# A change to a kernel

A Trainium2 kernel in raw Bass. Each change is traced through the code before it is run; then its result is given, and at the end why.

## The inputs

From the reference program:

~~~python
D_MODEL = 1024
BATCH = 1
SEQ = 512
DEPTH = 2
HEAD_DIM = 64
ROT_DIM = HEAD_DIM // 4
ROPE_THETA = 500000.0
A_HEADS = (D_MODEL // 2) // (2 * HEAD_DIM)
B_HEADS = (D_MODEL // 2) // HEAD_DIM
KV_LORA = D_MODEL // 4
IDX_HEADS = 4
IDX_DIM = 64
TOPK_MAX = 256
QBLOCK = 128
C_WIDTH = D_MODEL // 2
CONV_W = 3
POOL_WINDOWS = (2, 4, 8, 16)
POOL_WIDTH = D_MODEL // 2
POOL_GROUP = POOL_WIDTH // len(POOL_WINDOWS)
MEM_LEN = 256
X_HEADS = 4
X_HEAD_DIM = D_MODEL // 8
D_FF = 4 * D_MODEL
EPS = 1e-6
N_EVEN = (DEPTH + 1) // 2
N_ODD = DEPTH // 2
EVEN_SPLITS = (A_HEADS * 2 * HEAD_DIM, A_HEADS * 2 * HEAD_DIM, A_HEADS * 2 * HEAD_DIM,
               B_HEADS * HEAD_DIM, KV_LORA, IDX_HEADS * IDX_DIM, IDX_DIM, IDX_HEADS)
EVEN_IN = sum(EVEN_SPLITS)
ODD_SPLITS = (C_WIDTH, C_WIDTH, C_WIDTH, POOL_WIDTH)
ODD_IN = sum(ODD_SPLITS)
DEPTH_2 = 1
MIX_WIDTH = D_MODEL
MLSTM_WIDTH = MIX_WIDTH // 2
ATTN_WIDTH = MIX_WIDTH - MLSTM_WIDTH
MLSTM_HEADS = 4
MLSTM_QKV_BLOCK = 4
def setup_inputs(seed=0):
    out = dict(first_inputs(seed))
    for name, value in second_inputs(seed + 1).items():
        if name != "x":
            out[name + "_2"] = value
    return out
def setup_inputs(seed=0):
    import zlib
    import numpy as np
    out = dict(_drawn_inputs(seed))
    spreads = {}
    factors = {'g_xattn': 8.0,
     'g_mem': 5.953,
     'gq_x': 8.0,
     'gk_x': 8.0,
     'g_kv_b': 5.274,
     'gq_b': 8.0,
     'gk_b': 7.635,
     'g_kidx': 3.253,
     'pool_scale': 3.425,
     'b_ada_2': 6.75,
     'norm1_g_2': 8.0,
     'conv_b_2': 8.0,
     'b_igate_2': 171.256,
     'b_fgate_2': 3.873,
     'mlstm_norm_g_2': 64.0,
     'mlstm_skip_2': 8.0,
     'q_norm_g_2': 8.0,
     'k_norm_g_2': 8.0,
     'rel_bias_2': 8.0,
     'norm2_g_2': 8.0,
     'b_router_2': 22.88}
    for name, (base, spread) in spreads.items():
        noise = np.random.default_rng([zlib.crc32(name.encode()), seed]).standard_normal(out[name].shape)
        drawn = base * np.exp(spread * noise) if base else spread * noise
        out[name] = jnp.asarray(drawn.astype(out[name].dtype))
    for name, factor in factors.items():
        out[name] = (out[name] * factor).astype(out[name].dtype)
    return out
~~~

## The kernel

This version passes the check below. Parts that the changes do not touch are left out, as marked.

~~~python
from contextlib import ExitStack
import numpy as np
import concourse.bass as bass
from concourse import mybir
F32 = mybir.dt.float32
I32 = mybir.dt.int32
ACT = mybir.ActivationFunctionType
ALU = mybir.AluOpType
AX = mybir.AxisListType
P = 128
SEQ = 512
NT = SEQ // P
D = 1024
KD = D // P
BANK = 512
# ... lines 16 to 21 left out
EXPERTS = 16
CAP = 64
FE = 2048
class Counter:
    def __init__(self, g, name):
        self.g, self.name, self.base = g, name, g.totals.setdefault(name, 0)
        self.sem = g.sems[name] if name in g.sems else g.sems.setdefault(name, g.sem(name))
    def up(self):
        self.g.totals[self.name] += 1
        return self.sem
    def at(self, n):
        return self.sem, self.base + n
    def total(self):
        return self.sem, self.g.totals[self.name]
class Program:
    def __init__(self, nc, t, ctx):
# ... lines 38 to 41 left out
        self.tiles_done = self.sem("tiles_done")
# ... lines 43 to 47 left out
        self.dve_sem = self.sem("dve_chain")
# ... lines 49 to 51 left out
        self.psum = ctx.enter_context(nc.psum_tensor("banks", [P, 8, BANK], F32))
# ... lines 53 to 56 left out
    def counter(self, name):
        return Counter(self, name)
    def vlink(self, ins):
        self.dve_n += 1
        ins.then_inc(self.dve_sem, 1)
        self.nc.vector.wait_ge(self.dve_sem, self.dve_n)
# ... lines 63 to 74 left out
    def prefetch(self, sp, consumed):
        while self.issued < min(consumed + RING, len(self.groups)):
            g = self.issued
            if g >= RING:
                sp.wait_ge(self.tiles_done, self.done_at[g - RING])
# ... lines 80 to 87 left out
    def add(w, c0, c1, k0=0, k1=None):
# ... lines 89 to 133 left out
def row_scales(g):
    v = g.nc.vector
    total, mean, tmp = (g.row_stats[:, i, :] for i in range(3))
# ... lines 137 to 140 left out
def add_and_turn(g, act, gain, arrived, made):
    nc = g.nc
    first, kc = g.taken, g.groups[g.taken][1]
    base = []
# ... lines 145 to 149 left out
    with ExitStack() as ctx:
        square = g.sb(f"x_square{first}", [P, D], ctx=ctx)
# ... lines 152 to 156 left out
        def _(pe):
# ... lines 158 to 166 left out
            for b in range(2):
# ... lines 168 to 170 left out
                for m in range(NT):
# ... lines 172 to 178 left out
                    mm.then_inc(g.tiles_done, 1)
# ... lines 180 to 183 left out
        def _(dve):
# ... lines 185 to 192 left out
            for b in range(2):
                for m in range(NT):
                    dve.wait_ge(g.tiles_done, base[b] + m + 1)
# ... lines 196 to 201 left out
        def _(act_eng):
            def squares(t):
                act_eng.wait_ge(*added.at(NT + t + 1))
                g.alink(nc.scalar.activation(square[:], g.x[:, t, :], ACT.Square,
                                             accum_out=g.row_stats[:, 0, t:t + 1]))
# ... lines 207 to 220 left out
class Folded:
# ... lines 222 to 225 left out
    def __init__(self, g, act, per, sums, entry, order=None):
        self.g, self.act, self.per, self.sums = g, act, per, sums
        self.entry, self.order = entry, order or range(per)
        self.first, self.n, self.base = g.taken, 2 * per, g.tiles
# ... lines 230 to 247 left out
        bank = self.g.psum[:, self.BANK_OF[name], :]
# ... lines 249 to 252 left out
    def early(self, pe, j):
# ... lines 254 to 269 left out
        self.product(j, "s4", self.sums[:, j % 2, 3], self.quarter(j, 1, 1)).then_inc(self.early_done.up(), 1)
    def late(self, pe, j, names):
        s = self.sums[:, j % 2]
        for name in names:
# ... lines 274 to 284 left out
            else:
                pe.wait_ge(*self.mixed.at(4 * j + 4))
                self.product(j, name, self.rows(j, 1, 1), self.quarter(j, 1, 0)).then_inc(self.g.tiles_done, 1)
    def sum_rows(self, dve, j):
        v, s = self.g.nc.vector, self.sums[:, j % 2]
        self.entry["dve"](dve, j)
        if j >= 2:
            dve.wait_ge(self.g.tiles_done, self.base + j - 1)
# ... lines 293 to 310 left out
    def add(self, dve, p, names, scale=None):
        g, last = self.g, self.per * (p + 1) - 1
        for name in names:
            if name in self.EARLY:
                dve.wait_ge(*self.early_done.at(3 * last + self.EARLY.index(name) + 1))
            elif name == "a22":
                dve.wait_ge(g.tiles_done, self.base + last + 1)
# ... lines 318 to 332 left out
def fold_and_turn(g, act, gain, per, entry, scale=None, order=None):
    nc = g.nc
    turned, moved_v, moved_a = (g.counter(s) for s in ("x_turned", "x_moved_v", "x_moved_a"))
    at = g.taken
    with ExitStack() as ctx:
        square = g.sb(f"x_square{at}", [P, D], ctx=ctx)
# ... lines 339 to 401 left out
        def _(act_eng):
            def squares(t):
                act_eng.wait_ge(*fold.ready(t))
                g.alink(nc.scalar.activation(square[:], g.x[:, t, :], ACT.Square,
                                             accum_out=g.row_stats[:, 0, t:t + 1]))
# ... lines 407 to 421 left out
def attend_steps(g, name, steps, probs, keyed, scale, lag, entry, rows=None, beside=None):
    nc = g.nc
    S, B = len(steps), 4
# ... lines 425 to 452 left out
        at = 0 if step["apart"] else (s - ops[op_of[s]][0]) * P
        return (keyed[op_of[s] % 2][:, e, 0:n, at:at + P],
                g.psum[:, 4 + e, 0:step["nk"]].rearrange("p (j q) -> p j q", q=P))
    with ExitStack() as ctx:
        st = g.sb(name + "_stats", [P, 8, 4, 2], ctx=ctx)
        if rows:
# ... lines 459 to 461 left out
            total, mean, rstd = (small[:, i, :] for i in range(3))
# ... lines 463 to 629 left out
        def _(act):
            def exponent(s):
                step = steps[s]
                act.wait_ge(*s_peak.at(s + 1))
                for e in range(2):
                    p = place(s)[:, e, 0:step["nk"]]
                    ins = nc.scalar.activation(p, p, ACT.Exp, bias=st[:, s % 8, 1, e:e + 1], scale=-1.0,
                                               accum_out=st[:, s % 8, 2, e:e + 1])
# ... lines 638 to 646 left out
            def square(v):
# ... lines 648 to 651 left out
                nc.scalar.activation(gains[:, 0:P], steps[v]["out"], ACT.Square,
                                     accum_out=total[:, 4 * i + h:4 * i + h + 1]).then_inc(s_squared.up(), 1)
# ... lines 654 to 681 left out
    g.hT = g.sb("hT", [P, KD, SEQ])
# ... lines 683 to 693 left out
    at = 0
# ... lines 695 to 699 left out
def opening(g, keys, kw, cq, spare):
# ... lines 701 to 704 left out
    key_square, square = spare["ka"], spare["qa"].rearrange("p (r n) -> p r n", r=2)
# ... lines 706 to 731 left out
    base, first = g.tiles, g.taken
# ... lines 733 to 736 left out
    with ExitStack() as ctx:
# ... lines 738 to 748 left out
        both = g.sb("key_gains", [P, 2, P], ctx=ctx)
# ... lines 750 to 795 left out
        def _(pe):
# ... lines 797 to 802 left out
            for u, (kind, i, j) in enumerate(units):
# ... lines 804 to 853 left out
                mm.then_inc(g.tiles_done if u in projected else turned.up(), 1)
        def wait_source(eng, u):
            if u in projected:
                eng.wait_ge(g.tiles_done, base + projected.index(u) + 1)
# ... lines 858 to 860 left out
        def _(dve):
# ... lines 862 to 932 left out
            total, mean, rstd, tmp = (kst[:, i, :] for i in range(4))
# ... lines 934 to 947 left out
        def _(act):
# ... lines 949 to 982 left out
            nc.scalar.activation(square[:, 0, :], mem[:, 0, :], ACT.Square,
                                 accum_out=mst[:, 0, 0:1]).then_inc(mem_squared.up(), 1)
# ... lines 985 to 996 left out
            for i in range(NT):
                ins = nc.scalar.activation(square[:, 0, :], g.x[:, i, :], ACT.Square,
                                           accum_out=g.row_stats[:, 0, i:i + 1])
# ... lines 1000 to 1007 left out
            nc.scalar.activation(key_square, flat(krow), ACT.Square).then_inc(key_squared.up(), 1)
# ... lines 1009 to 1011 left out
def turn_pairs(g, x, scratch):
    v, h = g.nc.vector, x.shape[2]
    n = NT * h * 8
    tmp = [scratch[:, i * n:(i + 1) * n].rearrange("p (t h d) -> p t h d", t=NT, d=8) for i in range(4)]
# ... lines 1016 to 1027 left out
def cross_attention(g, l, kT, v):
    nc = g.nc
    first = g.taken
    base = g.tiles
# ... lines 1032 to 1035 left out
    q_moved, squared, summed, sums_read, scored, peaked = (g.counter(n) for n in (
# ... lines 1037 to 1039 left out
    with ExitStack() as ctx:
# ... lines 1041 to 1045 left out
        mean, tmp, rq, top, neg, total, inv = (st[:, i] for i in range(7))
# ... lines 1047 to 1054 left out
        def _(pe):
            w = g.slot(first, KD, BANK)
            def queries(h):
                if h >= 2:
                    pe.wait_ge(*squared.at(h - 1))
# ... lines 1060 to 1064 left out
                mm.then_inc(g.tiles_done, 1)
            def sums(h):
                pe.wait_ge(*squared.at(h + 1))
# ... lines 1068 to 1073 left out
            def scores(h):
# ... lines 1075 to 1077 left out
                if h == 3:
                    pe.wait_ge(*squared.at(4))
# ... lines 1080 to 1197 left out
        def _(act):
            def take(h):
                act.wait_ge(g.tiles_done, base + h + 1)
                nc.scalar.activation(qT[:, h, :], g.psum[:, h % 2, :], ACT.Copy).then_inc(q_moved.up(), 1)
                if h >= 2:
                    act.wait_ge(*summed.at(h - 1))
                nc.scalar.activation(sq[:, h % 2, :], g.psum[:, h % 2, :], ACT.Square).then_inc(squared.up(), 1)
            def exponents(h):
# ... lines 1206 to 1208 left out
                for i in range(NT):
                    nc.scalar.activation(probs[:, h % 2, i, :],
                                         g.psum[:, score_bank(h) + i // 2, (i % 2) * MEM:(i % 2) * MEM + MEM],
                                         ACT.Exp, bias=neg[:, h, i:i + 1], scale=rq[:, h, i:i + 1],
                                         accum_out=total[:, h, i:i + 1]).then_inc(exped.up(), 1)
# ... lines 1214 to 1238 left out
def up_folded(g, u, t1, t2, t4, beside=None):
    nc = g.nc
    first, base, n = g.taken, g.tiles, FF // BANK
# ... lines 1242 to 1250 left out
    opened, built, squared = (g.counter(s) for s in ("x_added", "x_turned", "x_moved_a"))
    half = SEQ // 2
# ... lines 1253 to 1267 left out
    def _(pe):
# ... lines 1269 to 1288 left out
        def later(b):
            for name in late:
# ... lines 1291 to 1300 left out
                else:
                    pe.wait_ge(*mixed.at(4 * b + 4))
                    product(name, quarter(b, 1, 0), b22).then_inc(g.tiles_done, 1)
# ... lines 1304 to 1311 left out
    def _(dve):
# ... lines 1313 to 1326 left out
        for b in range(n + 1):
# ... lines 1328 to 1349 left out
            if b:
# ... lines 1351 to 1363 left out
                dve.wait_ge(g.tiles_done, base + b)
# ... lines 1365 to 1367 left out
    def _(act):
        def square(c):
            g.alink(nc.scalar.activation(c, c, ACT.Relu))
            nc.scalar.activation(c, c, ACT.Square).then_inc(squared.up(), 1)
# ... lines 1372 to 1399 left out
    def down_pe(pe, j, name):
        if name == "a11" and j <= n:
            pe.wait_ge(*(rows_squared(j) if j < n else squared.at(4 * n)))
# ... lines 1403 to 1408 left out
    def down_dve(dve, j):
        if j <= n:
            dve.wait_ge(*(rows_squared(j) if j < n else squared.at(4 * n)))
# ... lines 1412 to 1423 left out
def index_select(g, dve, relued, read, wi, bias, scratch, small, topk=P):
# ... lines 1425 to 1465 left out
def even_inputs(g, ctx, rows, cq, kw, bias, QTa, KTa, QTb, KTb):
# ... lines 1467 to 1484 left out
    base, first = g.tiles, g.taken
# ... lines 1486 to 1490 left out
    done, index_squared, normed, read, squared, reduced, headed = (g.counter(n) for n in (
# ... lines 1492 to 1501 left out
    def wait_done(eng, un):
        if un[0] in order:
            eng.wait_ge(g.tiles_done, base + projected.index(un) + 1)
# ... lines 1505 to 1511 left out
    def _(pe):
        for n, (name, m) in enumerate(units):
# ... lines 1514 to 1518 left out
            if name in order:
# ... lines 1520 to 1528 left out
                mm.then_inc(g.tiles_done, 1)
# ... lines 1530 to 1548 left out
    def _(dve):
        v = nc.vector
        total, mean, rstd, tmp = (ist[:, i, :] for i in range(4))
# ... lines 1552 to 1556 left out
        def head_norm(name, gain):
            total, mean, rstd, tmp = (nst[:, i, :] for i in range(4))
            x = heads(rows[name][:], 64)
            dve.wait_ge(*squared.at(("kb", "qa", "ka", "qb").index(name) + 1))
# ... lines 1561 to 1574 left out
        g.vlink(v.tensor_scalar(mean[:, 0:4], total[:, 0:4], ROOT / 256, ROOT * EPS, ALU.mult, ALU.add))
        g.vlink(v.tensor_scalar(mean[:, 4:8], total[:, 4:8], ROOT / 64, ROOT * EPS, ALU.mult, ALU.add))
        rsqrt(g, rstd, mean, tmp)
# ... lines 1578 to 1589 left out
        index_select(g, dve, relued, read, wi, bias, scratch, small)
# ... lines 1591 to 1598 left out
    def _(act):
        def square(name):
            nc.scalar.activation(squares[name], flat(rows[name][:]), ACT.Square).then_inc(squared.up(), 1)
# ... lines 1602 to 1605 left out
        nc.scalar.activation(va[:, 0:1024].rearrange("p (t d) -> p t d", t=NT), cq[:, :, 0:256],
                             ACT.Square).then_inc(index_squared.up(), 1)
        nc.scalar.activation(va[:, 1024:1280].rearrange("p (t d) -> p t d", t=NT), kw[:, :, 0:64],
                             ACT.Square).then_inc(index_squared.up(), 1)
        for n, (name, m) in enumerate(units):
# ... lines 1611 to 1628 left out
            if (name, m) == ("vb", NT - 1):
                act.wait_ge(*free["a"].at(nth[n]))
                square("kb")
                act.wait_ge(*normed.at(3))
                square("qa")
            if (name, m) == ("qb", 0):
                act.wait_ge(*reduced.at(1))
                square("ka")
            if (name, m) == ("Tkb", 3):
                act.wait_ge(*free["a"].at(nth[n]))
                act.wait_ge(*reduced.at(3))
                square("qb")
def even_mixer(g, keys):
    nc = g.nc
    with ExitStack() as ctx:
        va, vb, qb, kb = (g.sb("e_" + n, [P, NT, BANK], ctx=ctx) for n in ("va", "vb", "qb", "kb"))
        bias = g.sb("e_bias", [P, 1152], ctx=ctx)
        QTb, KTb = g.sb("e_QTb", [P, 4, SEQ], ctx=ctx), g.sb("e_KTb", [P, 4, SEQ], ctx=ctx)
        QTa, KTa = g.hT[:, 0:4, :], g.hT[:, 4:8, :]
        with ExitStack() as c2:
# ... lines 1649 to 1652 left out
            even_inputs(g, c2, dict(qa=qa, ka=ka, va=va, qb=qb, kb=kb, vb=vb), cq, kw, bias, QTa, KTa, QTb, KTb)
        with ExitStack() as c2:
# ... lines 1655 to 1661 left out
            steps = [dict(apart=True, opens=True, nk=(i + 1) * P,
                          q=[QTa[64 * c:64 * c + 64, h, i * P:i * P + P] for c in range(2)],
                          k=[KTa[64 * c:64 * c + 64, h, 0:(i + 1) * P] for c in range(2)], bias=[causal(i)] * 2,
                          v=[va[:, j, h * P:h * P + P] for j in range(i + 1)],
                          out=ya[:, i, h * P:h * P + P]) for h in range(4) for i in range(NT)]
            steps += [dict(apart=False, opens=i % 2 == 0, nk=(i + 1) * P,
                           q=[QTb[64 * e:64 * e + 64, h, i * P:i * P + P] for e in range(2)],
                           k=[KTb[64 * e:64 * e + 64, h, 0:(i + 1) * P] for e in range(2)],
                           bias=[causal(0) if i == 0 else bias[:, offs[i]:offs[i] + (i + 1) * P]] * 2,
                           v=[[vb[:, j, (2 * h + e) * 64:(2 * h + e) * 64 + 64] for j in range(i + 1)] for e in range(2)],
                           **{"from": [0] * i + [P]},
                           out=g.hT[:, 4 + h, (i - 1) * P:(i + 1) * P]) for h in range(4) for i in range(NT)]
# ... lines 1674 to 1676 left out
            def first_of_fold(pe):
                pe.wait_ge(g.landed[fold_at % RING], 16 * (fold_at // RING + 1))
                g.nc.tensor.matmul(g.psum[:, 0, :], g.hT[:, 0, 0:P], g.slot(fold_at, 4, D)[:, 0, 0:BANK], start=True,
                                   stop=False)
            attend_steps(g, "e_att", steps, probs, keyed, 64 ** -0.5, 3,
                         inputs_moved, rows=dict(x=ya, gain=g.gain["g_sub_a"], factor=0.8, out=g.hT[:, 0:4, :],
# ... lines 1683 to 1693 left out
        fold_and_turn(g, g.hT, col(g, "g_xattn", 0), KD // 4, dict(pe=mixed_pe, dve=mixed_dve, ahead=1))
def odd_mixer(g):
    nc, t = g.nc, g.t
    base, first, half = g.tiles, g.taken, SEQ // 2
# ... lines 1698 to 1708 left out
    opened, built, scaled, convolved, written, joined = (g.counter(s) for s in (
        "x_added", "x_turned", "x_moved_v", "probs", "freed_a", "joined"))
# ... lines 1711 to 1714 left out
    b11, b12, b21, b22 = (g.hT[:, 4 * c:4 * c + 4, a * half:a * half + half] for c in range(2) for a in range(2))
    with ExitStack() as ctx:
        yT = g.sb("o_yT", [P, KD, SEQ], ctx=ctx)
        with ExitStack() as c2:
            t1, t2, t4 = (g.sb(f"o_tokens{i}", [P, 4, half], ctx=c2)[:] for i in range(3))
            u, z, cv, sm, hc = (g.sb("o_" + n, [P, NT, SEQ], ctx=c2) for n in ("u", "z", "conv", "sums", "hc"))
# ... lines 1721 to 1749 left out
            def _(pe):
# ... lines 1751 to 1776 left out
                def later(b):
                    for name in late:
# ... lines 1779 to 1788 left out
                        else:
                            pe.wait_ge(*mixed.at(4 * b + 4))
                            seven(name, quarter(b, 1, 0), b22).then_inc(g.tiles_done, 1)
# ... lines 1792 to 1810 left out
            def _(dve):
# ... lines 1812 to 1859 left out
                def close(b):
                    dve.wait_ge(g.tiles_done, base + b + 1)
# ... lines 1862 to 1972 left out
    half, exact = 16, 8
# ... lines 1974 to 2028 left out
def second_inputs(g, u, mod, aq, head_sums, square, diag, st, sums, turned_parts, entry):
# ... lines 2030 to 2032 left out
    fold = Folded(g, u, per, sums, entry)
# ... lines 2034 to 2041 left out
    squared, scaled, turned, moved_v, moved_a, aq_squared, aq_read, aq_moved = (g.counter(n) for n in (
        "squared", "scaled", "turned", "moved_v", "moved_a", "aq_squared", "aq_read", "aq_moved"))
    parts = (0, 1, 3, 4)
    rows = [(2, 0), (2, 1), (5, 0), (5, 1)]
    total, mean, rstd, tmp = (st[:, i, :] for i in range(4))
# ... lines 2047 to 2054 left out
    def _(pe):
# ... lines 2056 to 2074 left out
        def queries(m):
# ... lines 2076 to 2082 left out
            for k in range(KD):
                mm = nc.tensor.matmul(g.psum[:, 3 + m, :], g.hT[:, k, m * P:m * P + P], w[:, k, :], start=(k == 0),
                                      stop=(k == KD - 1))
            mm.then_inc(g.tiles_done, 1)
# ... lines 2087 to 2115 left out
    def _(dve):
        v = nc.vector
        def norm(t):
            dve.wait_ge(*squared.at(t + 2))
            two = slice(t, t + 2)
            g.vlink(v.tensor_scalar(mean[:, two], total[:, two], ROOT / D, ROOT * EPS, ALU.mult, ALU.add))
            rsqrt(g, rstd[:, two], mean[:, two], tmp[:, two])
            for i in (t, t + 1):
                v.tensor_scalar(diag[:, i, :], g.ident[:], rstd[:, i:i + 1], None, ALU.mult).then_inc(scaled.up(), 1)
        def move(t, bank):
            dve.wait_ge(*turned.at(2 * t + 1))
            for k in range(4):
                ins = v.tensor_scalar(g.hT[:, k, t * P:t * P + P], g.psum[:, bank, k * P:k * P + P],
                                      g.modc[:, 1, k:k + 1], g.modc[:, 0, k:k + 1], ALU.mult, ALU.add)
            ins.then_inc(moved_v.up(), 1)
        def sum_part(i):
            if i == 0:
                v.tensor_reduce(select, g.ident[:].rearrange("p (q c) -> p c q", q=4), AX.X, ALU.add)
            g.vlink(v.transpose(square, mod[:, parts[i] * D:(parts[i] + 1) * D]))
            v.tensor_reduce(part_sums[:, i, :], square.rearrange("p (b r) -> p b r", r=32), AX.X, ALU.add).then_inc(
# ... lines 2136 to 2175 left out
        for m in range(NT):
            dve.wait_ge(*aq_squared.at(m + 1))
            v.tensor_reduce(head_sums[:, 0, 8 * m:8 * m + 8],
                            square[:, (m % 2) * BANK:(m % 2) * BANK + BANK].rearrange("p (h d) -> p h d", d=64),
                            AX.X, ALU.add).then_inc(aq_read.up(), 1)
    @block.scalar
    def _(act):
# ... lines 2183 to 2185 left out
        def squares(t):
            act.wait_ge(*fold.ready(t))
            if t:
                act.wait_ge(*squared.at(t))
            nc.scalar.activation(square, g.x[:, t, :], ACT.Square, accum_out=total[:, t:t + 1]).then_inc(
                squared.up(), 1)
        def move(t, half, bank):
            act.wait_ge(*turned.at(2 * t + half + 1))
            for k in range(4):
                ka = 4 * half + k
                ins = nc.scalar.activation(g.hT[:, ka, t * P:t * P + P], g.psum[:, bank, k * P:k * P + P],
                                           ACT.Identity, bias=g.modc[:, 0, ka:ka + 1], scale=g.modc[:, 1, ka:ka + 1])
# ... lines 2198 to 2208 left out
        act.wait_ge(*squared.at(NT))
        for m in range(NT):
            act.wait_ge(g.tiles_done, aq_base + m + 1)
            if m >= 2:
                act.wait_ge(*aq_read.at(m - 1))
            nc.scalar.activation(square[:, (m % 2) * BANK:(m % 2) * BANK + BANK], g.psum[:, 3 + m, :],
                                 ACT.Square).then_inc(aq_squared.up(), 1)
            nc.scalar.activation(aq[:, m, :], g.psum[:, 3 + m, :], ACT.Copy).then_inc(aq_moved.up(), 1)
    return aq_moved
def mixed_inputs(g, arena, part, skip, oT, xcT, aq, ak, av, qkT, hr, head_sums, bias, bias_landed, aq_moved):
# ... lines 2219 to 2229 left out
    banks = [7, 4, 0, 1, 2, 3, 7, 4, 7, 7, 7, 7]
# ... lines 2231 to 2238 left out
    base = {}
    for name in ("xm", "o", "ak", "av"):
        base[name] = g.tiles
# ... lines 2242 to 2252 left out
        g.counter(n) for n in ("scores", "diff", "exp", "weighted", "masked", "num", "finished", "filled",
                                       "f_squared", "f_read", "h_squared", "h_read"))
    turned, moved, gain_made, h_scaled, skip_gated = (
        g.counter(n) for n in ("headed", "normed", "gain_made", "exped", "rooted"))
# ... lines 2257 to 2266 left out
    def _(sp):
        sp.wait_ge(g.tiles_done, down_done)
# ... lines 2269 to 2278 left out
        for h in range(8):
# ... lines 2280 to 2282 left out
            sp.dma_start(bias[:, h, :], src).then_inc(bias_landed[min(h // 2, 2)], 16)
# ... lines 2284 to 2309 left out
    def _(pe):
# ... lines 2311 to 2314 left out
        def across(name, ws, m, bank):
            for k in range(KD):
                mm = nc.tensor.matmul(g.psum[:, bank, :], ws[:, k, m * P:m * P + P], g.hT[:, k, :], start=(k == 0),
                                      stop=(k == KD - 1))
            mm.then_inc(g.tiles_done, 1)
# ... lines 2320 to 2354 left out
        for k in range(KD):
            mm = nc.tensor.matmul(g.psum[:, 4, :], wp[:, k, :], g.hT[:, k, :], start=(k == 0), stop=(k == KD - 1))
# ... lines 2357 to 2377 left out
        for n, (h, d) in enumerate(scan):
# ... lines 2379 to 2395 left out
            for k in range(KD):
                mm = nc.tensor.matmul(g.psum[:, 7, :], g.hT[:, k, m * P:m * P + P], ws[:, k, :], start=(k == 0),
                                      stop=(k == KD - 1))
            mm.then_inc(g.tiles_done, 1)
# ... lines 2400 to 2429 left out
    def _(dve):
# ... lines 2431 to 2456 left out
        total, mean, rstd, tmp = (head_sums[:, i, :] for i in range(4))
        def scales():
            g.vlink(v.tensor_scalar(mean, total, ROOT / 64, ROOT * EPS, ALU.mult, ALU.add))
            rsqrt(g, rstd, mean, tmp)
# ... lines 2461 to 2480 left out
        at = g.psum[:, 4, 0:256].rearrange("p (t d x) -> p t d x", d=2, x=32)[:, :, :, 0:4]
# ... lines 2482 to 2501 left out
        def finish(n):
# ... lines 2503 to 2506 left out
            sums = numbers(P, P + 1, n)[:, :, :, 0]
            low, inv = (den[:, i, :].rearrange("p (b t) -> p b t", b=2) for i in range(2))
            en = enT[:, :, d, h].rearrange("p (b t) -> p b t", b=2)
            g.vlink(v.scalar_tensor_tensor(low, sums, -1.0, en, ALU.mult, ALU.max))
            g.vlink(v.tensor_tensor(low, sums, low, ALU.max))
# ... lines 2512 to 2555 left out
    def _(act):
        def take_xm(m):
            act.wait_ge(g.tiles_done, base["xm"] + m + 1)
            nc.scalar.activation(xmT[:, m, :], g.psum[:, m, :], ACT.Copy).then_inc(xm_moved.up(), 1)
        def silu(m):
            act.wait_ge(*summed.at(m + 1))
            b = COLS["conv_b_2"] + m
            nc.scalar.activation(xcT[:, m, :], xcT[:, m, :], ACT.Silu, bias=g.cols[:, b:b + 1]).then_inc(
# ... lines 2564 to 2571 left out
        def take_o(m, bank):
            act.wait_ge(g.tiles_done, base["o"] + m + 1)
# ... lines 2574 to 2584 left out
        nc.scalar.activation(eg, eg, ACT.Ln, bias=1.0).then_inc(lned.up(), 1)
# ... lines 2586 to 2612 left out
        for n, (h, d) in enumerate(scan):
# ... lines 2614 to 2617 left out
            if n % 2 and n > 2:
# ... lines 2619 to 2621 left out
                nc.scalar.activation(hr_square, hr[:, :, (n // 2 - 1) * P:(n // 2) * P], ACT.Square).then_inc(
                    h_squared.up(), 1)
            name, m = ("ak", n) if n < NT else ("av", n - NT)
            act.wait_ge(g.tiles_done, base[name] + m + 1)
            if name == "ak":
                if m:
                    act.wait_ge(*f_read.at(m))
                nc.scalar.activation(ak_square, g.psum[:, 7, :], ACT.Square).then_inc(f_squared.up(), 1)
# ... lines 2630 to 2633 left out
        def move(i):
# ... lines 2635 to 2640 left out
            else:
                n = COLS["mlstm_norm_g_2"] + c
                ins = nc.scalar.activation(g.hT[:, c, :], g.psum[:, banks[i], :], ACT.Copy, scale=g.cols[:, n:n + 1])
# ... lines 2644 to 2647 left out
        def move_row(act, c):
            if c == 0:
                act.wait_ge(*s_fin.at(N))
                act.wait_ge(*h_read.at(3))
                nc.scalar.activation(hr_square, hr[:, :, 3 * P:4 * P], ACT.Square).then_inc(h_squared.up(), 1)
# ... lines 2653 to 2657 left out
def gated_heads(g, skip, oT, before):
# ... lines 2659 to 2663 left out
    def on_pool(pool):
        for h in range(4):
            pool.wait_ge(*before["rows"][h])
            pool.wait_ge(*mixed[0].at(6 + h))
            nc.gpsimd.tensor_tensor(g.hT[:, h, :], g.hT[:, h, :], oT[:, h, :], ALU.mult).then_inc(opened.up(), 1)
        for h in range(4):
            pool.wait_ge(*opened.at(h + 1))
            pool.wait_ge(*mixed[0].at(10 + h))
            nc.gpsimd.tensor_tensor(g.hT[:, h, :], g.hT[:, h, :], skip[:, h, :], ALU.add).then_inc(gated.up(), 1)
    out_at = g.taken
    def out_ahead(pe, ks):
        if 0 in ks:
            pe.wait_ge(g.landed[out_at % RING], 16 * (out_at // RING + 1))
        for k in ks:
            pe.wait_ge(*gated.at(k + 1))
            nc.tensor.matmul(g.psum[:, 0, :], g.hT[:, k, 0:P], g.slot(out_at, KD, BANK)[:, k, :], start=(k == 0),
                             stop=False)
# ... lines 2681 to 2687 stand in the diff
    g.done_at += [base + 2 * NT - 1, base + 2 * NT]
    g.taken = first + 2
    gate1 = mod[:, 2 * D:3 * D]
    loaded = g.sem("router_loaded")
    bank_read, x_added, squared = (g.counter(n) for n in ("bank_moved", "x_added", "squared"))
    x_turned, x_moved, logits_done, constant_done, weights_scaled, scaled, peaked, exponents, shares, shares_turned = (
        g.counter(n) for n in ("x_turned", "x_moved_a", "scored", "made", "weighted", "scaled",
                               "peak", "probs", "normed", "headed"))
# ... lines 2696 to 2698 left out
    tmp = mod[:, 0:2 * BANK].rearrange("p (b n) -> p b n", b=2)
    lists = [mod[0:E, a:a + CAP + P] for a in (2 * BANK, 2 * BANK + CAP + P)]
    found = mod[0:E, 2 * BANK + 2 * (CAP + P):2 * BANK + 4 * CAP + 2 * P]
    larger = mod[0:E, 1600:1600 + CAP]
    top = mod[0:E, 1700:1708]
    searched = [lists[0][:, CAP:], lists[1], lists[0], lists[1][:, CAP:]]
    sorted_in = [lists[1][:, 0:CAP], lists[0][:, 0:CAP], found[:, 0:CAP], found[:, CAP:2 * CAP]]
    at = [3 * D]
    def take(*shape):
        n = int(np.prod(shape))
        o = mod[:, at[0]:at[0] + n]
        at[0] += n
        names = "abc"[:len(shape)]
        return o.rearrange("p (" + " ".join(names) + ") -> p " + " ".join(names), **dict(zip(names, shape)))
# ... lines 2713 to 2719 stand in the diff
          [late["xT"][:, 2 * HALF:3 * HALF, :]] * NT]
    w = [g.slot(first + b, KD, BANK) for b in range(2)]
    def sync(sp):
        sp.wait_ge(*late["out"])
        sp.dma_start(wr, t["w_router_2"][0].rearrange("(k p) e -> p k e", p=P)).then_inc(loaded, 16)
        sp.dma_start(br, spread(t["b_router_2"], E)).then_inc(loaded, 16)
        late["preload"](sp, range(3))
        sp.wait_ge(*late["rows_gated"].at(4))
        late["preload_apart"](sp)
        g.prefetch(sp, first + 2)
        sp.wait_ge(g.tiles_done, base + 2 * NT)
        late["preload"](sp, range(3, 4))
        sp.wait_ge(*x_added.at(2 * NT))
# ... lines 2733 to 2742 left out
    def tensor(pe):
        def turn_half(m, half):
            n = 2 * m + half
            pe.wait_ge(*x_added.at(n + 1))
            if m:
                pe.wait_ge(*x_moved.at(n - 1))
            for c in range(HALF):
                k = half * HALF + c
                mm = nc.tensor.transpose(g.psum[:, 4 + half, c * P:c * P + P], g.x[:, m, k * P:k * P + P], g.ident[:])
            mm.then_inc(x_turned.up(), 1)
        def logits_half(m, half):
# ... lines 2754 to 2756 left out
            for c in range(HALF):
                k = half * HALF + c
                mm = nc.tensor.matmul(g.psum[:, 6, m * E:m * E + E], xT[half][m][:, c, :], wrn[:, k, :],
# ... lines 2760 to 2762 left out
        def turn_shares(m):
            pe.wait_ge(*shares.at(m + 1))
            nc.tensor.transpose(g.psum[0:E, 7, m * P:m * P + P], aff[:, m, :], g.ident[:]).then_inc(
                shares_turned.up(), 1)
        def constant_row():
            pe.wait_ge(loaded, 32)
            for k in range(KD):
                mm = nc.tensor.matmul(g.psum[:, 7, 4 * E:5 * E], g.modc[:, 2, k:k + 1].to_broadcast([P, P]), wr[:, k, :],
                                      start=(k == 0), stop=(k == KD - 1))
            mm.then_inc(constant_done.up(), 1)
        def between(u, k):
            m, b = u // 2, u % 2
            if (u, k) == (1, 1):
                constant_row()
                pe.wait_ge(*weights_scaled.at(1))
            if b and k == 4:
                turn_half(m, 0)
            if b and k == 6:
                logits_half(m, 0)
            if not b and m and k == 3:
                turn_half(m - 1, 1)
            if not b and m and k == 6:
                logits_half(m - 1, 1)
            if b and m and k == 1:
# ... lines 2787 to 2793 stand in the diff
            for k in range(0 if u else HALF, KD):
                between(u, k)
                if u == 0 and k == HALF:
                    pe.wait_ge(*late["read"])
# ... lines 2798 to 2803 stand in the diff
        logits_half(NT - 1, 1)
        unread(g, 0, 2)
        turn_shares(NT - 1)
        unread(g, 0, 6)
        pe.wait_ge(*cut.at(1))
        nc.tensor.transpose(g.psum[:, 6, 5 * E:6 * E], top[:, 7:8].to_broadcast([E, P]), g.ident[0:E, 0:E]).then_inc(
            cut_turned.up(), 1)
        unread(g, 0, 1)
        pe.wait_ge(*numbered.at(2))
        pe.wait_ge(*marked.at(1))
        ranked_in = g.psum[:, 7, 0:NT * 2 * E].rearrange("p (t w e) -> p t w e", t=NT, w=2)
# ... lines 2815 to 2817 left out
        nc.tensor.matmul(ranked_in[:, :, 1, :], ones, total.unsqueeze(1).to_broadcast([P, NT, E]), start=False,
                         stop=True).then_inc(ranked.up(), 1)
        unread(g, 0, 1)
    def scalar(act):
        def exponent(m):
            act.wait_ge(*peaked.at(m + 1))
            nc.scalar.activation(aff[:, m, :], logits[:, m, :], ACT.Exp, bias=bias[:, m:m + 1], scale=-1.0,
                                 accum_out=sums[:, m:m + 1]).then_inc(exponents.up(), 1)
        for u in range(2 * NT):
# ... lines 2827 to 2837 stand in the diff
            nc.scalar.activation(xT[half][m], g.psum[:, 4 + half, :].rearrange("p (c s) -> p c s", c=HALF),
                                 ACT.Copy).then_inc(x_moved.up(), 1)
        exponent(NT - 1)
    def vector(dve):
        v = nc.vector
        def add_unit(u):
            m, b = u // 2, u % 2
            dve.wait_ge(g.tiles_done, base + u + 1)
            cols = slice(b * BANK, b * BANK + BANK)
            ins = v.tensor_tensor(tmp[:, u % 2, :], g.psum[:, u % 4, :], gate1[:, cols], ALU.mult)
# ... lines 2848 to 2857 stand in the diff
        def logit_rows(m):
            dve.wait_ge(*logits_done.at(m + 1))
            g.vlink(v.scalar_tensor_tensor(logits[:, m, :], g.psum[:, 6, m * E:m * E + E], g.rstd[:, m:m + 1],
                                           constant, ALU.mult, ALU.add))
            v.tensor_reduce(bias[:, m:m + 1], logits[:, m, :], AX.X, ALU.min).then_inc(peaked.up(), 1)
        def share_rows(m):
            dve.wait_ge(*exponents.at(m + 1))
            g.vlink(v.reciprocal(share[:, m:m + 1], sums[:, m:m + 1]))
            v.tensor_scalar(aff[:, m, :], aff[:, m, :], share[:, m:m + 1], None, ALU.mult).then_inc(shares.up(), 1)
        def share_columns(m):
            dve.wait_ge(*shares_turned.at(m + 1))
            g.vlink(v.tensor_copy(lists[m % 2][:, CAP:], g.psum[0:E, 7, m * P:m * P + P]))
        def rounds(m, a, z):
            for r in range(a, z):
                eight = sorted_in[m][:, 8 * r:8 * r + 8]
                g.vlink(v.max(eight, searched[m]))
                if r < CAP // 8 - 1:
                    g.vlink(v.match_replace(searched[m], eight, searched[m], -1.0))
        dve.wait_ge(loaded, 32)
        v.scalar_tensor_tensor(wrn, wr, -1.0, g.modc[:, 3, :].unsqueeze(2).to_broadcast([P, KD, E]), ALU.mult,
# ... lines 2878 to 2880 left out
        add_unit(0)
        dve.wait_ge(*constant_done.at(1))
        v.scalar_tensor_tensor(constant, g.psum[:, 7, 4 * E:5 * E], -1.0, br, ALU.mult, ALU.subtract)
        add_unit(1)
# ... lines 2885 to 2887 left out
        add_unit(2)
        share_columns(0)
        rounds(0, 0, 5)
        add_unit(3)
        row_scale(1)
        rounds(0, 5, 8)
        logit_rows(1)
        share_rows(1)
        add_unit(4)
        share_columns(1)
        rounds(1, 0, 5)
        add_unit(5)
        row_scale(2)
        rounds(1, 5, 8)
        logit_rows(2)
# ... lines 2903 to 2916 stand in the diff
        v.tensor_reduce(top[:, 7:8], larger, AX.X, ALU.min).then_inc(cut.up(), 1)
        dve.wait_ge(*cut_turned.at(1))
        threshold = g.psum[:, 6, 5 * E:6 * E].unsqueeze(1).to_broadcast([P, NT, E])
        v.tensor_tensor(marks[:, :, 0, :], aff, threshold, ALU.is_gt)
        g.vlink(v.tensor_tensor(marks[:, :, 1, :], aff, threshold, ALU.is_equal))
        v.tensor_copy(before[:, 0, :, :], marks[:, 0, :, :]).then_inc(marked.up(), 1)
        g.vlink(v.tensor_tensor(before[:, 1, :, :], marks[:, 0, :, :], marks[:, 1, :, :], ALU.add))
        g.vlink(v.tensor_tensor(before[:, 2, :, :], before[:, 1, :, :], marks[:, 2, :, :], ALU.add))
        v.tensor_tensor(total, before[:, 2, 0, :], marks[:, 3, 0, :], ALU.add).then_inc(summed.up(), 1)
        dve.wait_ge(*ranked.at(1))
        g.vlink(v.tensor_tensor(ranks, g.psum[:, 7, 0:NT * 2 * E].rearrange("p (t w e) -> p t w e", t=NT, w=2), marks,
# ... lines 2928 to 2940 left out
def experts(g, late, mod, gate2, out):
    nc, t = g.nc, g.t
    pairs, nf = EXPERTS // 2, FE // BANK
    per = 4 * nf + 8
    slots = 2 * RING
    half = KD // 2
# ... lines 2947 to 2956 left out
    earlier = [(g0 + (s - g0) % RING) // RING for s in range(RING)] + [0] * RING
# ... lines 2958 to 2972 left out
        at = {}
# ... lines 2974 to 3016 left out
    base = g.tiles
# ... lines 3018 to 3025 left out
    hT = mod[:, 0:FE].rearrange("p (f s) -> p f s", s=P)
# ... lines 3027 to 3035 left out
    def _(sp):
        opening[0](sp)
        def load(i, chunks, freed=None):
            j = chunks[0]
            sp.wait_ge(g.tiles_done, i * per + (base + chunks[-1] + 1 - slots if freed is None else freed))
# ... lines 3041 to 3044 left out
        for q in range(2):
# ... lines 3046 to 3048 left out
            for k in range(half):
                for c, (into, src) in enumerate(chunks):
                    if k < half - 1:
                        sp.wait_ge(*parts_read.at(9 * q + 3 * k + c + 1))
                    else:
                        sp.wait_ge(g.tiles_done, base + first_loads[3 * q + c][1])
# ... lines 3055 to 3058 left out
        sp.wait_ge(g.tiles_done, base + in_own + 1)
# ... lines 3060 to 3069 left out
        sp.wait_ge(g.tiles_done, (pairs - 1) * per + (base + per - slots))
# ... lines 3071 to 3074 left out
        for c, (at, n) in enumerate(cuts):
# ... lines 3076 to 3080 left out
    def _(pe):
# ... lines 3082 to 3095 left out
        def pair_of_groups(part, i, j, bank, lhs, start, stop, gathered=False):
            for q in range(2):
# ... lines 3098 to 3115 left out
                mm.then_inc(g.tiles_done, 1)
# ... lines 3117 to 3125 left out
        def first_parts(k):
            q = k // half
            pe.wait_ge(*first_x.at(k + 1))
            for bank, j in enumerate((q, 2 + q, 4 + q)):
# ... lines 3130 to 3135 left out
                mm.then_inc(parts_read.up() if k % half < half - 1 else g.tiles_done, 1)
# ... lines 3137 to 3174 left out
        def last_chunk(n):
# ... lines 3176 to 3179 left out
            for k in range(KD):
                if n == 3 and k and k % 2 == 0:
                    pe.wait_ge(part_landed[k // 2 - 1], 16)
                for e in range(2):
                    mm = nc.tensor.matmul(g.psum[64 * e:64 * e + 64, bank, 0:BANK // 2],
                                          hT[:, (n % 2) * KD + k, 64 * e:64 * e + 64], w[:, e, k, :],
                                          start=(n % 2 == k == 0), stop=(n % 2 == 1 and k == KD - 1))
            mm.then_inc(g.tiles_done, 1)
        def pair(i, first, last):
# ... lines 3189 to 3214 left out
            for b in range(1 if last else 2):
                for kg in range(2):
                    pair_of_groups(part, i, 4 * nf + 4 * b + 2 * kg, 6 + b, lambda k: hT[:, kg * KD + k, :],
# ... lines 3218 to 3239 left out
    def _(act):
        opening[3](act)
        act.wait_ge(*all_primed.at(1))
        def copied(i, b):
            act.wait_ge(s_turn.sem, i * nf + (s_turn.base + b + 1))
            nc.scalar.activation(hT[:, 4 * b:4 * b + 4, :],
                                 g.psum[:, 4 + b % 2, :].rearrange("p (c s) -> p c s", c=4),
                                 ACT.Copy).then_inc(s_copy.up(), 1)
        def pair(i, first):
            for b in range(nf):
                act.wait_ge(g.tiles_done, i * per + (base + 4 * b + (4 if first and b == 0 else 2)))
# ... lines 3251 to 3263 left out
        at, n = cuts[2]
# ... lines 3265 to 3268 left out
    def _(dve):
# ... lines 3270 to 3304 left out
        def pair(i, first, last):
# ... lines 3306 to 3308 left out
            for b in range(nf):
# ... lines 3310 to 3312 left out
                dve.wait_ge(g.tiles_done, i * per + (base + 4 * b + (5 if first and b == 0 else 4)))
# ... lines 3314 to 3322 left out
            if last:
                for c, (at, n) in enumerate(cuts):
                    dve.wait_ge(g.tiles_done, i * per + (base + 4 * nf + 4 + 2 * c))
# ... lines 3326 to 3328 left out
            for b in range(0 if last else 2):
                dve.wait_ge(g.tiles_done, i * per + (base + 4 * nf + 4 * b + 4))
# ... lines 3331 to 3351 left out
def second_block(g, out):
# ... lines 3353 to 3357 left out
    with ExitStack() as ctx:
# ... lines 3359 to 3372 left out
        bias = part(10240, 8, 896)
        bias_landed = [g.sem(f"distance_bias_landed_{i}") for i in range(3)]
        skip = g.extra[:, 0:2 * D].rearrange("p (h s) -> p h s", h=4)
        moved = mixed_inputs(g, arena, part, skip, oT, xcT, aq, ak, av, qkT, hr, head_sums, bias, bias_landed, aq_moved)
# ... lines 3377 to 3379 left out
        steps = [dict(apart=False, opens=i % 2 == 0, nk=SEQ, q=[QT[64 * e:64 * e + 64, p, i * P:i * P + P] for e in range(2)],
                      k=[KT[64 * e:64 * e + 64, p, :] for e in range(2)],
                      bias=[bias[:, 2 * p + e, 384 - P * i:896 - P * i] for e in range(2)],
                      v=[[av[:, j, (2 * p + e) * 64:(2 * p + e) * 64 + 64] for j in range(NT)] for e in range(2)],
                      out=g.hT[:, 4 + p, (i - 1) * P:(i + 1) * P], ready=[landed(2 * p + e) for e in range(2)],
# ... lines 3385 to 3391 left out
        late = dict(two_slots=arena[:, 0:8192], slots=[arena[:, i * 4096:(i + 1) * 4096] for i in range(3)] + [flat(g.hT)], h2=part(12288, NT, D),
                    xT=part(16384, 12, P), y=arena[:, 16384:16384 + D], xc=part(17408, KD, P),
                    slot=arena[:, 18432:18432 + CAP], hot=part(18496, NT, P), gated=part(19008, NT, P),
                    sg=arena[:, 19520:19520 + SEQ], scaled_hot=part(19008, NT, P), aff=stats[:, 0:NT * EXPERTS].rearrange("p (t e) -> p t e", t=NT),
                    pos=stats[:, NT * EXPERTS:2 * NT * EXPERTS].rearrange("p (t e) -> p t e", t=NT),
# ... lines 3397 to 3451 left out
~~~

## The check

Each version is built for the chip and then run in the instruction-level simulator with its race detector on. The run must end, and the outputs must be finite and agree with the reference within bounds. A version can fail by a data race, a semaphore race, a deadlock, NaN or inf, wrong values, a read of memory that it has not written, or a refusal by the build. The simulator fills memory that was never written with NaN and refuses most reads of bytes that still belong to an earlier tile. The race detector takes semaphore waits and drains, with what follows from them, as order. Queue order serves between TensorE's matmuls and transposes, except in the row-tile case below; on another engine it does not order a compute instruction's write after an earlier compute instruction's read, whatever the distance. It also counts as data races, when nothing orders them, two engines on one PSUM bank and 32-partition quadrant, reads included; two matmuls from different row tiles of one tiling mode into one bank and quadrant; and two Pool instructions in which different Q7 cores both read or both write the same 16 partitions, the cores being counted from each operand's start partition. A wait on an engine's compute instruction covers its earlier compute instructions. Most reads of SBUF or PSUM bytes last written under another tensor's name are refused, padding included.

## Change 1, to the kernel above

~~~diff
--- before.py
+++ after.py
@@ -2681,7 +2681,8 @@
     return dict(before, follow=follow, pool=on_pool, rows_gated=gated, apart=g.hT[:, 6:8, :], ahead=out_ahead)
 def close_parts(g, late, mod):
     nc, t = g.nc, g.t
-    E, HALF = EXPERTS, KD // 2
+    E, HALF, QUARTER = EXPERTS, KD // 2, BANK // 2
+    half_made, half_added = g.counter("fold_early"), g.counter("fold_late")
     first = g.taken
     base = g.tiles
     g.tiles += 2 * NT
@@ -2713,7 +2714,7 @@
     square, tri, ones, offset = take(BANK), take(P), take(P), take(P)
     wr, wrn, br, constant = take(KD, E), take(KD, E), take(E), take(E)
     marks, ranks, before, total, logits = take(NT, 2, E), take(NT, 2, E), take(NT - 1, 2, E), take(E), take(NT, E)
-    bias, sums, share = take(NT), take(NT), take(NT)
+    bias, sums, share, last_sum = take(NT), take(NT), take(NT), take(1)
     lo_sums, mean, scratch, hi_sums = (g.row_stats[:, i, :] for i in (0, 1, 2, 4))
     aff, pos, h2, hot, slot = late["aff"], late["pos"], late["h2"], late["hot"], late["slot"]
     xT = [[late["xT"][:, (m % 2) * HALF:(m % 2) * HALF + HALF, :] for m in range(NT)],
@@ -2787,7 +2788,7 @@
                 turn_shares(m - 1)
         for b in range(2):
             pe.wait_ge(g.landed[(first + b) % RING], 16 * ((first + b) // RING + 1))
-        for u in range(2 * NT):
+        for u in range(2 * NT - 1):
             m, b = u // 2, u % 2
             if u >= 4:
                 pe.wait_ge(*bank_read.at(u - 3))
@@ -2798,6 +2799,18 @@
                 mm = nc.tensor.matmul(g.psum[:, u % 4, :], g.hT[:, k, m * P:m * P + P], w[b][:, k, :],
                                       start=(k == 0), stop=(k == KD - 1))
             mm.then_inc(g.tiles_done, 1)
+        pe.wait_ge(*bank_read.at(4))
+        for n in range(2):
+            for k in range(KD):
+                if k % 2 == 0:
+                    between(2 * NT - 1, (n * KD + k) // 2)
+                mm = nc.tensor.matmul(g.psum[:, 3, n * QUARTER:(n + 1) * QUARTER],
+                                      g.hT[:, k, (NT - 1) * P:NT * P], w[1][:, k, n * QUARTER:(n + 1) * QUARTER],
+                                      start=(k == 0), stop=(k == KD - 1))
+            if n == 0:
+                mm.then_inc(half_made.up(), 1)
+            else:
+                mm.then_inc(g.tiles_done, 1)
         pe.wait_ge(*bank_read.at(5))
         unread(g, 0, 1)
         turn_half(NT - 1, 1)
@@ -2827,11 +2840,20 @@
             m, half = u // 2, u % 2
             if not half and m:
                 exponent(m - 1)
-            act.wait_ge(*x_added.at(u + 1))
-            if u:
+            if u < 2 * NT - 1:
+                act.wait_ge(*x_added.at(u + 1))
+                if u:
+                    act.wait_ge(*squared.at(u))
+                nc.scalar.activation(square, g.x[:, m, half * BANK:half * BANK + BANK], ACT.Square,
+                                     accum_out=(lo_sums, hi_sums)[half][:, m:m + 1]).then_inc(squared.up(), 1)
+            else:
+                act.wait_ge(*half_added.at(1))
                 act.wait_ge(*squared.at(u))
-            nc.scalar.activation(square, g.x[:, m, half * BANK:half * BANK + BANK], ACT.Square,
-                                 accum_out=(lo_sums, hi_sums)[half][:, m:m + 1]).then_inc(squared.up(), 1)
+                nc.scalar.activation(square[:, 0:QUARTER], g.x[:, m, BANK:BANK + QUARTER], ACT.Square,
+                                     accum_out=hi_sums[:, m:m + 1]).then_inc(squared.up(), 1)
+                act.wait_ge(*x_added.at(u + 1))
+                nc.scalar.activation(square[:, QUARTER:BANK], g.x[:, m, BANK + QUARTER:2 * BANK], ACT.Square,
+                                     accum_out=last_sum).then_inc(squared.up(), 1)
             act.wait_ge(*x_turned.at(u + 1))
             if half and m:
                 act.wait_ge(*logits_done.at(m))
@@ -2848,10 +2870,26 @@
             ins.then_inc(bank_read.up(), 1)
             dve.wait_ge(*bank_read.at(u + 1))
             v.tensor_tensor(g.x[:, m, cols], tmp[:, u % 2, :], g.x[:, m, cols], ALU.add).then_inc(x_added.up(), 1)
+        def add_last_unit(n):
+            m, u = NT - 1, 2 * NT - 1
+            a, z = n * QUARTER, (n + 1) * QUARTER
+            dve.wait_ge(*(half_made.at(1) if n == 0 else (g.tiles_done, base + u + 1)))
+            ins = v.tensor_tensor(tmp[:, 1, a:z], g.psum[:, 3, a:z], gate1[:, BANK + a:BANK + z], ALU.mult)
+            if n == 0:
+                g.vlink(ins)
+            else:
+                ins.then_inc(bank_read.up(), 1)
+                dve.wait_ge(*bank_read.at(u + 1))
+            v.tensor_tensor(g.x[:, m, BANK + a:BANK + z], tmp[:, 1, a:z], g.x[:, m, BANK + a:BANK + z],
+                            ALU.add).then_inc((x_added if n else half_added).up(), 1)
+        def first_sums():
+            dve.wait_ge(*squared.at(2 * NT))
+            c = slice(NT - 1, NT)
+            g.vlink(v.tensor_tensor(lo_sums[:, c], lo_sums[:, c], hi_sums[:, c], ALU.add))
         def row_scale(m):
             c = slice(m, m + 1)
-            dve.wait_ge(*squared.at(2 * m + 2))
-            g.vlink(v.tensor_tensor(mean[:, c], lo_sums[:, c], hi_sums[:, c], ALU.add))
+            dve.wait_ge(*squared.at(2 * m + (2 if m < NT - 1 else 3)))
+            g.vlink(v.tensor_tensor(mean[:, c], lo_sums[:, c], hi_sums[:, c] if m < NT - 1 else last_sum, ALU.add))
             g.vlink(v.tensor_scalar(mean[:, c], mean[:, c], ROOT / D, ROOT * EPS, ALU.mult, ALU.add))
             rsqrt(g, g.rstd[:, c], mean[:, c], scratch[:, c])
             v.tensor_copy(share[:, c], g.rstd[:, c]).then_inc(scaled.up(), 1)
@@ -2903,14 +2941,16 @@
         share_rows(2)
         add_unit(6)
         share_columns(2)
-        rounds(2, 0, 5)
-        add_unit(7)
-        rounds(2, 5, 6)
+        rounds(2, 0, 3)
+        add_last_unit(0)
+        rounds(2, 3, 6)
+        first_sums()
+        add_last_unit(1)
+        rounds(2, 6, 7)
         row_scale(3)
         logit_rows(3)
-        rounds(2, 6, 7)
+        rounds(2, 7, 8)
         share_rows(3)
-        rounds(2, 7, 8)
         share_columns(3)
         rounds(3, 0, 8)
         g.vlink(v.tensor_tensor(larger, sorted_in[2], sorted_in[3][:, ::-1], ALU.max))
~~~

### Trace

1. The hunks in diff order.
   - Names: `QUARTER = 256`; counters `half_made` ("fold_early") and `half_added` ("fold_late").
   - Scratch: one more column of `mod`, `last_sum = take(1)`.
   - PE: the unit loop shrinks from 8 to 7 trips. Unit 7 becomes two column groups of 256, both in `g.psum[:, 3, ...]`. The first raises `half_made`, the second `tiles_done`.
   - ACT: trip 7 squares two quarters of `g.x[:, 3, 512:1024]`, into `hi_sums` and `last_sum`, with two increments of `squared`.
   - DVE: `add_last_unit(n)` and `first_sums()` are new, and `row_scale(3)` waits for 9 squares and adds `last_sum`.
   - DVE order: rounds of list 2 are split 0-3, 3-6, 6-7, 7-8 around the new calls.

2. Scratch. `take` starts at 3072. Its calls take 896 (square, tri, ones, offset), 288 (router parts), 432 (marks to logits) and 12 columns, then 1 for `last_sum`, so it ends at 3072 + 1629 = 4701. The view's names are "a", giving `[P, 1]`. Its only writer is the accumulator output of the second ACT square, and its reader is `row_scale(3)` behind `squared.at(9)`. The column is written before it is read.

3. Counter values of `tiles_done`. `g.tiles += 2 * NT` reserves 8. Units 0 to 6 give 7 increments and the group n=1 gives the eighth. `add_last_unit(1)` waits for `base + u + 1` = base + 8. `half_made` uses a semaphore of its own, so the count stays 8. The base of each new counter is taken at its creation from the totals, so a previous use of "fold_early" raises the base and `at(1)` means the next increment.

4. Bank 3 before unit 7. Its former content is unit 3, read by `add_unit(3)`, which raises `bank_read` to 4. PE now has `pe.wait_ge(*bank_read.at(4))`, equal to the former u - 3 with u = 7. The old contents are safe.

5. The `between` calls. With `k % 2 == 0`, n=0 visits k = 0, 2, 4, 6 and gives `between(7, 0..3)`; n=1 gives `between(7, 4..7)`. Every argument from 0 to 7 comes once, so the share transposition, `turn_half(3, 0)` at 4 and `logits_half(3, 0)` at 6 all still happen.

6. Could the new DVE order deadlock with PE? `half_made` needs `turn_shares(2)`, which waits for `shares.at(3)`. DVE makes that in `share_rows(2)`, ahead of `add_unit(6)`. `share_columns(2)` then needs the transposition from `between(7, 1)`, which depends on nothing later. `turn_half(3, 0)` waits for `x_added.at(7)`, raised by `add_unit(6)`. It also waits for `x_moved.at(5)`, from ACT trip 4. No cycle shows here.

7. ACT against DVE. Trip 6 needs `x_added` 7 and `x_turned` 7; the latter comes from the first `between` of n=1. Trip 7 waits for `half_added.at(1)` and `squared.at(7)`, squares columns 512 to 767, raising `squared` to 8, then waits for `x_added.at(8)` and raises it to 9. DVE's `first_sums` waits for 8, which needs only `add_last_unit(0)` and PE progress through `turn_half(3, 0)`. `add_last_unit(1)` comes after and gives `x_added` 8. `row_scale(3)` waits for 9. The printed values meet.

8. The sums. `first_sums` writes `lo_sums[:, 3]` = lo + first quarter, linked by `g.vlink`; then mean = lo + `last_sum`. The indices of `row_stats` are 0, 1, 2, 4, all distinct. The squares cover 0-511, 512-767 and 768-1023, so the row total is whole. ACT's read of columns 512-767 and DVE's write of 768-1023 are disjoint bytes of `g.x`.

9. `tmp[:, 1, a:z]` in unit 7 was last used by `add_unit(5)`, whose reader raised `x_added` to 6. Is the overwrite ordered after that read on DVE? ACT trip 5 waits for `x_added.at(6)` and then raises `squared` to 6; `row_scale(2)` waits for that on DVE. That wait carries the order. Within unit 7, the n=0 multiply is linked before its add, and n=1 uses other columns.

10. Accumulation bits in bank 3. The n=0 group ends with `stop` at k = 7 before n=1 begins with `start=True`. The PSUM page of the Trainium skill says that such a first matmul clears the bits of the whole bank but not its data. Group 0 is already complete, so its sums stay.

11. Bank 3 while both halves are live. The question is whether DVE's read of the first half can meet PE's writes of the second. PE issues
    `mm.then_inc(half_made.up(), 1)`
    after n=0, k=7, and continues with n=1 into `g.psum[:, 3, 256:512]`, on all 128 partitions. DVE does
    `dve.wait_ge(*(half_made.at(1) if n == 0 ...))`
    and reads `g.psum[:, 3, 0:256]`, again on all 128 partitions. The bank and all four quadrants are the same; only the columns differ.

12. Is there a wait that puts those n=1 matmuls after the read? In n=1 the first `between(7, 4)` waits for `x_added.at(7)`, which is `add_unit(6)`. On DVE that comes before `share_columns(2)`, `rounds(2, 0, 3)` and `add_last_unit(0)`, so it does not cover the read. `between(7, 6)` runs `logits_half(3, 0)`. Part of its body is left out, but it stands only before k = 4 of n=1, so the matmuls k = 0 to 3 have already been issued. None of the printed PE waits is on `half_added`.

13. Is there a wait the other way, putting the read after all n=1 matmuls? Before the read DVE waits for `half_made.at(1)`, raised by the n=0 group. Its earlier waits are for `shares_turned.at(3)`, from `between(7, 1)`, and for linked DVE instructions. The `tiles_done` wait for base + 8 comes only in `add_last_unit(1)`, after the read. So at least the n=1 matmuls k = 0 to 3 and the DVE multiply are unordered in both directions. The Trainium skill's PSUM page states that TensorE writes and VectorE reads of one bank and quadrant collide even at disjoint columns, and that the guard has to be by bank and quadrant. The check counts this as a data race.

14. The later neighbours. `pe.wait_ge(*bank_read.at(5))` before `unread(g, 0, 1)` concerns bank 0, unit 4's. `turn_half(3, 1)` waits for `x_added.at(8)`, and a wait on that DVE add covers the earlier quarter's add. Nothing here fails ahead of step 13.

15. Forecast. The arithmetic, counts and order of the queues appear to hold. The fault is the pair in bank 3: n=1 matmuls against the `add_last_unit(0)` read, with no order on any schedule. A race report should come first; the values would otherwise be expected to agree.

Verdict before the run: it fails with a data race (chance of passing: 4 in 100).

### Result

The version failed with a data race.

~~~text
PsumBankConflict: PSUM bank conflict (core 0): DVE READ(banks) and the earlier PE WRITE(banks) both use PSUM bank 3, partitions 0-31, and nothing orders them: the earlier instruction is PE instruction #3668 and engine DVE is only synchronized with PE instructions through #3660.
Prior Instruction I-11487 :  PE Matmult out=[dt.float32@banks_set+1792:[[4096, 128], [1, 256]]] in=[dt.float32@ring_set+1792:[[16384, 128], [1, 256]], dt.float32@hT_set+1920:[[4096, 128], [1, 128]]] start_tensor_calc=False stop_tensor_calc=False tile_size=(128, 128) tile_position=(0, 0) 
Current Instruction I-12890 : DVE TensorTensor wait:S[fold_early]>=181 out=[dt.float32@mod_set+512:[[6144, 128], [1, 256]]] in=[dt.float32@banks_set+1536:[[4096, 128], [1, 256]], dt.float32@mod_set+2560:[[6144, 128], [1, 256]]] op=AluOpType.mult  update:S[dve_chain]++1
~~~

## Why change 1 failed

Another version passed the same check. Against the failing version:

~~~diff
--- before.py
+++ after.py
@@ -2804,7 +2804,9 @@
             for k in range(KD):
                 if k % 2 == 0:
                     between(2 * NT - 1, (n * KD + k) // 2)
-                mm = nc.tensor.matmul(g.psum[:, 3, n * QUARTER:(n + 1) * QUARTER],
+                if n and k == 0:
+                    pe.wait_ge(*bank_read.at(6))
+                mm = nc.tensor.matmul(g.psum[:, (3, 1)[n], n * QUARTER:(n + 1) * QUARTER],
                                       g.hT[:, k, (NT - 1) * P:NT * P], w[1][:, k, n * QUARTER:(n + 1) * QUARTER],
                                       start=(k == 0), stop=(k == KD - 1))
             if n == 0:
@@ -2874,7 +2876,7 @@
             m, u = NT - 1, 2 * NT - 1
             a, z = n * QUARTER, (n + 1) * QUARTER
             dve.wait_ge(*(half_made.at(1) if n == 0 else (g.tiles_done, base + u + 1)))
-            ins = v.tensor_tensor(tmp[:, 1, a:z], g.psum[:, 3, a:z], gate1[:, BANK + a:BANK + z], ALU.mult)
+            ins = v.tensor_tensor(tmp[:, 1, a:z], g.psum[:, (3, 1)[n], a:z], gate1[:, BANK + a:BANK + z], ALU.mult)
             if n == 0:
                 g.vlink(ins)
             else:
~~~

Unit 7's second column group stays in bank 3 while DVE is released to read the first group there. `mm.then_inc(half_made.up(), 1)` follows n=0. PE then writes `g.psum[:, 3, 256:512]`. `add_last_unit(0)` waits only for `half_made.at(1)` before it reads `g.psum[:, 3, 0:256]`.

In the message, the read starts at 1536 = 3·512. The matmul I-11487 writes at 1792 = 1536 + 256, with operand `hT_set+1920` = 3·512 + 384, so it is n=1, k=3. DVE knows PE through #3660, likely n=0, k=7. #3668 fits four transposes and k=0 to 3 after it.

The deciding rule is in the check's text, the message and the Trainium skill's PSUM page: two engines need an order per bank and 32-partition quadrant, even at disjoint columns. In the passing kernel `dve.wait_ge(g.tiles_done, base + u + 1)` placed each read after the unit's last matmul, and the next unit used another bank.

The repair's `(3, 1)[n]`, in both the matmul and the DVE read, moves n=1 to bank 1. `pe.wait_ge(*bank_read.at(6))` puts that write after unit 5's reader. This cures the conflict. A chip would be harmed if the accesses overlap: the PSUM page measured `PSUM_COLLISION`, status 1004, and mostly wrong data for colliding readers. This kernel on a chip: not run.

The trace in hindsight. The forecast was right. Steps 11 to 13 decided it: the same bank and quadrants, and no wait in either direction. The message confirms their n=1, k=3 matmul. Step 13 is false in its list, "Its earlier waits are for `shares_turned.at(3)`, from `between(7, 1)`, and for linked DVE instructions": DVE also waits for `tiles_done` at base + 7 in `add_unit(6)` and `exponents.at(3)` in `share_rows(2)`. Neither covers n=1, so the finding stands. The scratch end of 4701, the `squared` count of 9 and the `between` arguments 0 to 7 recount correctly. Step 12 touched the left-out body of `logits_half` but did not depend on it. The other version's pass settles the checker's view of the remaining order and values, steps 6 to 9 included, since it keeps those lines.

To carry over. When one matmul unit is split into column groups so that another engine can read the first early, check that the later groups' writes go to another bank than that read, or are ordered with it; disjoint columns of one bank and quadrant are not enough.
